# A change to a kernel

A Trainium2 kernel in raw Bass. Each change is traced through the code before it is run; then its result is given, and at the end why.

## The inputs

From the reference program:

~~~python
D_MODEL = 1024
BATCH = 1
SEQ = 512
DEPTH = 1
DEC_BATCH = 8
DEC_SEQ = 1
PAST_LEN = 2048
PAGE_SIZE = 128
D_CONV = 512
CONV_W = 3
N_HEADS = 8
KV_HEADS = 2
HPG = N_HEADS // KV_HEADS
HEAD_DIM = 64
D_ATTN = N_HEADS * HEAD_DIM
KV_ROW = 2 * KV_HEADS * HEAD_DIM
CMP_STRIDE = 16
CMP_RATIO = 2
CMP_BLK = CMP_STRIDE * CMP_RATIO
CMP_HID = 128
SEL_BLK = 64
TOP_N = 16
WINDOW = 512
N_BRANCH = 3
D_FF = 2816
ROPE_THETA = 10000.0
EPS = 1e-6
Q_BLK = 64
NEG = -1e30
BIG = 1e9
IN_SPLITS = (D_CONV, D_CONV, D_CONV, D_ATTN, KV_ROW, KV_ROW, KV_ROW, N_HEADS * N_BRANCH, 2 * D_MODEL)
N_IN = sum(IN_SPLITS)
kernel_name = 'macaron_shortconv_nsa_hybrid_step'
~~~

The reference program's inputs, by name, type and shape:

~~~text
x_prompt: float32 [1, 512, 1024]
x_sample: float32 [8, 1, 1024]
cache_cmp_kv: float32 [1, 160, 128, 2, 2, 64]
cache_sel_kv: float32 [1, 160, 128, 2, 2, 64]
state_win_kv: float32 [1, 8, 512, 2, 2, 64]
state_conv: float32 [1, 8, 2, 512]
page_table: int32 [8, 16]
norm_ffn1: float32 [1, 1024]
ffn1_w_gate: float32 [1, 1024, 2816]
ffn1_w_up: float32 [1, 1024, 2816]
ffn1_w_down: float32 [1, 2816, 1024]
norm_mix: float32 [1, 1024]
w_mix_in: float32 [1, 1024, 4888]
conv_w: float32 [1, 3, 512]
w_cmpk1: float32 [1, 2, 16, 64, 128]
w_cmpk2: float32 [1, 128, 64]
pe_cmpk: float32 [1, 32, 64]
w_cmpv1: float32 [1, 2, 16, 64, 128]
w_cmpv2: float32 [1, 128, 64]
pe_cmpv: float32 [1, 32, 64]
w_conv_out: float32 [1, 512, 1024]
w_attn_out: float32 [1, 512, 1024]
w_mix_out: float32 [1, 1024, 1024]
norm_ffn2: float32 [1, 1024]
ffn2_w_gate: float32 [1, 1024, 2816]
ffn2_w_up: float32 [1, 1024, 2816]
ffn2_w_down: float32 [1, 2816, 1024]
norm_final: float32 [1024]
~~~

## The kernel

This version passes the check below. Parts that the changes do not touch are left out, as marked.

~~~python
from contextlib import ExitStack
import numpy as np
import concourse.bass as bass
from concourse import mybir
F32 = mybir.dt.float32
F32R = mybir.dt.float32r
I32 = mybir.dt.int32
U32 = mybir.dt.uint32
ALU = mybir.AluOpType
ACT = mybir.ActivationFunctionType
AX = mybir.AxisListType
P = 128
D = 1024
SEQ = 512
DB = 8
T = SEQ + DB
HT = T // 2
DC = D // P
DFF = 2816
DFC = DFF // P
PAST = 2048
PAGE = 128
CH = 16
NCH = PAST // CH
NCMP = NCH - 1
PCH = SEQ // CH
PCMP = PCH - 1
HD = 64
NH = 8
KVH = 2
HPG = NH // KVH
ROW = 2 * KVH * HD
DCV = 512
NSEL = PAST // 64 + 1
TOP = 16
EPS = 1e-6
BIG = 1e9
NEG = -1e30
SCALE = HD ** -0.5
C_Q = 3 * DCV
C_KV = C_Q + NH * HD
C_GN = C_KV + 3 * ROW
C_GB = C_GN + NH * 3
QT = SEQ // P
WS = 4
KA = 12
KB = DFC - KA
FFN_UNITS = 2 * DFC + 2 * DC
# ... lines 49 to 52 left out
U_END = U_F2 + FFN_UNITS
# ... lines 54 to 57 left out
G_X = 0
G_ST = [DC, DC + 1 + FFN_UNITS, U_F2 + DC + 2]
OFF_F1, OFF_M, OFF_F2 = DC + 1, DC + 2, DC + 3
def phase_of(u):
    for base in (U_F1, U_F2):
        if base <= u < base + FFN_UNITS:
            v = u - base
            return DC if v < 24 else KA if v < 32 else DC if v < 52 else KB
    if U_M3 <= u < U_M4:
        return DC if (u - U_M3) % 8 < 4 else 4
    return DC
def group(u):
    return u + (OFF_F1 if u < U_M1 else OFF_M if u < U_F2 else OFF_F2)
def load_of(u):
    if u < U_M3:
        return u // 2, u % 2
    return L_M3 + (u - U_M3) // 2, (u - U_M3) % 2
def load_unit(n):
    return 2 * n if n < L_M3 else U_M3 + 2 * (n - L_M3)
def load_incs(n):
    if n in (L_M1 + 6, L_M1 + 7):
        return 32
    if L_M3 <= n < L_M4 and (n - L_M3) % 4 == 3:
        return 32
    return 16
def raw_count(n):
    return sum(load_incs(k) for k in range(n % 2, n + 1, 2))
def build(nc, a):
    with ExitStack() as ctx:
        base = 16512
        def at(name, off, shape, dt=F32):
            return nc.alloc_sbuf_tensor_at(name, shape, dt, offset=base + off)
        def sem(name):
            return ctx.enter_context(nc.semaphore(name))
        CHB = T * 4
        X0, W0, T0 = 0, 3 * DC * CHB, 3 * DC * CHB + 2 * 12288 + 2 * 24576
# ... lines 94 to 104 left out
        def small(name, shape, dt=F32):
            n = int(np.prod(shape[1:])) * 4
            t = at(name, o[0], shape, dt)
            o[0] += (n + 31) // 32 * 32
            return t
# ... lines 110 to 121 left out
        w2 = small("w2", [P, 2, HD])
        hpe = small("hpe", [P, 2])
# ... lines 124 to 131 left out
        mcs = small("mcs", [NCMP, NSEL])
# ... lines 133 to 136 left out
        kcP = small("kcP", [P, PCMP])
        vcP = small("vcP", [PCMP, P])
# ... lines 139 to 144 left out
        sst = small("sst", [64, 16])
        bump = small("bump", [P, 4])
        zz = small("zz", [P, 64], F32R)
        A0 = (o[0] + 31) // 32 * 32
        HB = KA * CHB
        hh = at("hh", A0, [P, KA, T], F32R)
        hl = at("hl", A0 + HB, [P, KA, T], F32R)
# ... lines 152 to 156 left out
        Q = at("Q", A0 + 8 * CHB, [P, 4, T])
# ... lines 158 to 164 left out
        XC = [at(f"XC{k}", X0 + 16384 * k, [NCH, CH, ROW]) for k in range(2)]
        XT = [at("XTk", X0 + 32768, [P, 8, 4, NCH]), at("XTv", A0, [P, 8, 4, NCH])]
# ... lines 167 to 169 left out
        SH = [at(f"SH{k}", T0 + 4096 + 2048 * k, [P, 4, NCMP]) for k in range(2)]
        per = at("per", T0 + 8192, [16, 2, P])
        pet = at("pet", T0 + 9216, [P, 2, 16])
        scr = at("scr", T0 + 10240, [DB, 2 * DCV])
        GB = [at(f"GB{k}", W0 + 16384 * k, [NCH, CH, ROW]) for k in range(2)]
        xcp = at("xcp", W0 + 43648, [PCH, CH, ROW])
        w1p = [at("w1pk", W0 + 60032, [P, 16, P]), at("w1pv", W0 + 32768, [P, 16, P])]
        NPS = PAST + 1 + SEQ + P
        ps = at("ps", W0 + 32768, [64, NPS])
        pst = at("pst", W0 + 43648, [P, 21, 64])
        sm = [at(f"sm{k}", W0 + 49152 + 5120 * k, [P, QT * (QT + 1) // 2 * P]) for k in range(2)]
        ptp = at("ptp", W0 + 59392, [P, QT, SEQ])
        kt = [at(f"kt{k}", W0 + 67584 + 2048 * k, [P, SEQ]) for k in range(2)]
        xtp = [at(f"xtp{k}", W0 + (40960, 68224)[k], [P, 8, KVH, PCH]) for k in range(2)]
        qp = at("qp", A0 + 12 * CHB, [P, DB, 72])
        wt = [at(f"wt{k}", T0 + 4096 * k, [P, 4, ROW]) for k in range(2)]
        qz = at("qz", T0 + 4 * CHB, [P, KVH, SEQ])
# ... lines 187 to 189 left out
        qps = [at(f"qps{k}", T0 + 7 * CHB + 1568 + 256 * k, [P, 64]) for k in range(2)]
        pcS = at("pcS", W0 + 49152, [NCMP, 16])
        scr16 = at("scr16", W0 + 49216, [16, NSEL])
        rk16 = at("rk16", W0 + 49376, [16, NSEL])
        cmp3 = at("cmp3", W0 + 59392, [16, NSEL, NSEL])
        eq3 = at("eq3", W0 + 49984, [16, NSEL, NSEL])
        tie3 = at("tie3", W0 + 54368, [16, NSEL, NSEL])
        sb64 = at("sb64", W0 + 49536, [64, NSEL])
        shp = [at(f"shp{k}", T0 + 10400 + 256 * k, [P, KVH * PCMP]) for k in range(2)]
        trow = at("trow", T0 + 4 * CHB, [10, DCV])
        gnT = at("gnT", T0 + 7 * CHB, [24, T])
        zr = at("zr", W0 + 71680, [P, SEQ], F32R)
        o64 = at("o64", T0 + 7 * CHB + 1024, [64, P])
        om = at("om", T0 + 7 * CHB + 1568, [64, P])
        oT64 = at("oT64", T0, [P, 64])
        oS = at("oS", T0 + 256, [P, 32])
        yr = [at(f"yr{k}", A0 + 4096 * k, [P, D]) for k in range(QT + 1)]
        bank = ctx.enter_context(nc.psum_tensor("bank", [P, 8, 512], F32))
        def acc(g):
            return bank[:, 2 * (g % WS):2 * (g % WS) + 2, 0:HT]
        def flat(g, n, p=P):
            return bank[0:p, 2 * (g % WS):2 * (g % WS) + 2, :].rearrange("p a b -> p (a b)")[:, 0:n]
        def two(t):
            return t.rearrange("p (a b) -> p a b", a=2)
        def halves(xt, s, bk):
            half = slice(HD * (s % 2), HD * (s % 2) + HD)
            dst = xt[half, s // 2 * 2:s // 2 * 2 + 2, :, :].rearrange("p s (b g) c -> p s b g c", g=KVH)
            for g in range(KVH):
                yield dst[:, :, :, g, :], bank[HD * g:HD * (g + 1), bk, :].rearrange("p (s b c) -> p s b c", s=2, b=2)
        gscr = nc.dram_tensor("gate_scratch", [DB, 24], F32, kind="Internal").ap()
# ... lines 220 to 232 left out
            sem, ("m_step", "kv_ready", "v_ready", "vch_done", "vcl_done", "gn_sig"))
        sc_ready = sem("sc_ready")
        tp_done, tp_ev = sem("tp_done"), sem("tp_emptied")
        out_s, win_s, gscr_s, g64_loaded, xcp_loaded, w1p_loaded, tie_loaded = map(
            sem, ("out_stored", "win_stored", "gate_scratch_stored", "g64_loaded", "xcp_loaded", "w1p_loaded", "tie_loaded"))
        cph_done, cph_act, cpo_done, cpo_ev = map(sem, ("cph_done", "cph_act", "cpo_done", "cpo_emptied"))
        qp_ready, scm_done, scs_ready, sc_nm, sc_exp, pcn_ready, pct_done, pcs_ready, imp_done, selb_ready, selx_done = map(
            sem, ("qp_ready", "score_cmp_done", "scs_ready", "sc_nm", "sc_exp", "pcn_ready", "pct_done", "pcs_ready",
                  "imp_done", "selb_ready", "selx_done"))
        s_step, qps_ready, kt_used, zz_ready = map(sem, ("s_step", "qps_ready", "kt_used", "zz_ready"))
# ... lines 243 to 247 left out
        keys_rd, sv_done, sv_rd, vn_done, o64_ready, o64_tp, os_hi = map(sem, ("keys_read", "sample_pv", "sample_pv_read", "vnew_done", "o64_ready", "o64_turned", "os_hi"))
# ... lines 249 to 253 left out
            def __init__(self, eng, s):
                self.eng, self.s, self.n, self.i, self.per = eng, s, 0, None, 0
            def did(self, ins):
                ins.then_inc(self.s, 1)
                self.n += 1
                return self.n
            def wait(self, n=None):
                n = self.n if n is None else n
                self.eng.wait_ge(self.s, n if self.i is None else n + self.i * self.per)
            def loop(self, i, per):
                self.i, self.per, self.first = i, per, self.n
            def end(self, times):
                assert self.n - self.first == self.per, (self.n - self.first, self.per)
                self.n = self.first + self.per * times
                self.i = None
        TB = 9
        TBS = TB + 40
        TBP = TBS + 3
        block = ctx.enter_context(nc.Block())
        @block.sync
        def _(sp):
            for r in range(8):
                sp.dma_start(ptab[r:P - 7 + r:8, :], a["page_table"].rearrange("b p -> p b"),
                             allow_slow_non_contiguous=True).then_inc(ptab_loaded, 16)
            sp.dma_start(sub[:, :], a["c_sub"]).then_inc(ptab_loaded, 16)
            sp.dma_start(ident[:, :], a["c_ident"]).then_inc(ident_loaded, 16)
            sp.dma_start(scr[:, :], a["state_conv"][0].rearrange("b k d -> b (k d)")).then_inc(cmpw_loaded, 16)
            for k, n in enumerate(("k", "v")):
                sp.dma_start(per[:, k, :], a[f"pe_cmp{n}"][0].rearrange("(j r) d -> j (r d)", r=2)).then_inc(cmpw_loaded, 16)
                sp.dma_start(w1[:, k, :, :], a[f"w_cmp{n}1"][0].rearrange("r s d h -> (r s d) h")
                             .rearrange("(j p) h -> p j h", p=P)).then_inc(cmpw_loaded, 16)
                sp.dma_start(w2[:, k, :], a[f"w_cmp{n}2"][0]).then_inc(cmpw_loaded, 16)
            for k, n in enumerate(("norm_ffn1", "norm_mix", "norm_ffn2", "norm_final")):
                src = a[n] if n == "norm_final" else a[n][0]
# ... lines 288 to 297 left out
            def slot_free(n, i=None, units=0):
                if n < 2 and i is None:
                    return
                u = load_unit(n - 1) if i is None else load_unit(n) - 2
                sp.wait_ge(lo_done, u if i is None else u + i * units)
# ... lines 303 to 320 left out
            def kview(w):
                return w.rearrange("(k p) n -> p k n", p=P)
# ... lines 323 to 326 left out
            for m in range(12):
# ... lines 328 to 336 left out
                else:
                    sp.dma_start(raw[s][:, 0:DC, 0:24], wm[:, :, C_GN:C_GB]).then_inc(raw_loaded[s], 16)
            sp.wait_ge(tp_ev, 4)
            for r, nm in enumerate(("cmp_kv_prompt", "sel_kv_prompt", "win_kv_prompt")):
                sp.dma_start(a[nm].rearrange("l b (t p) c h d -> p (l b t) (c h d)", p=P),
                             rows[:, :, r * ROW:(r + 1) * ROW]).then_inc(xcp_loaded if r == 0 else out_s, 16)
            sp.wait_ge(grp_done, group(U_M3 - 1) + 1)
            for k, n in enumerate(("k", "v")):
                sp.dma_start(w1p[k][:, :, :], a[f"w_cmp{n}1"][0].rearrange("r s d h -> (r s d) h")
                             .rearrange("(j p) h -> p j h", p=P)).then_inc(w1p_loaded, 16)
            sp.wait_ge(xcp_loaded, 16)
            sp.dma_start(xcp[:], a["cmp_kv_prompt"].rearrange("l b (t s) c h d -> (l b t) s (c h d)", s=CH))\
                .then_inc(xcp_loaded, 16)
            sp.wait_ge(tp_ev, 5)
            for r, nm in enumerate(("cmp_kv_sample", "sel_kv_sample")):
                sp.dma_start(a[nm].rearrange("l b t c h d -> (l b t) (c h d)"), srows[:, r * ROW:(r + 1) * ROW])\
                    .then_inc(out_s, 16)
            sp.dma_start(a["win_kv_sample"][0, :, SEQ - 1].rearrange("b c h d -> b (c h d)"), srows[:, 2 * ROW:3 * ROW])\
                .then_inc(win_s, 16)
            sp.wait_ge(tp_ev, 6)
            sp.dma_start(a["conv_prompt"][0, 0], trow[0:2, :]).then_inc(out_s, 16)
            sp.dma_start(a["conv_sample"][0, :, 1, :], trow[2:10, :]).then_inc(out_s, 16)
            sp.wait_ge(tp_ev, 7)
            sp.dma_start(gscr, gts[:, :]).then_inc(gscr_s, 16)
            sp.wait_ge(gscr_s, 16)
            sp.dma_start(g64[:, :], gscr.rearrange("b (h c) -> (b h) c", c=3)).then_inc(g64_loaded, 16)
            sp.wait_ge(tp_done, 9)
            sp.dma_start(tie3[:], a["c_tie"]).then_inc(tie_loaded, 16)
            sp.wait_ge(win_s, 32)
            wv = a["win_kv_sample"][0].rearrange("b (t p) c h d -> p b t (c h d)", p=P)
            for s in range(2):
                sp.dma_start(wt[s][:, :, :], wv[:, s, :, :]).then_inc(wt_loaded[s], 16)
            with sp.Fori(0, 3) as i:
                for s in range(2):
                    sp.wait_ge(tp_done, i * 10 + (TB + 5 * s + 5))
                    sp.dma_start(wt[s][:, :, :], wv[:, bass.ds(i * 2 + (2 + s), 1), :, :]
                                 .rearrange("p b t e -> p (b t) e")).then_inc(wt_loaded[s], 16)
            for s in range(2):
                sp.wait_ge(tp_done, TB + 30 + 5 * s + 5)
                sp.dma_start(wt[s][:, :, :], wv[:, s, :, :]).then_inc(wt_loaded[s], 16)
            with sp.Fori(0, 3) as i:
                for s in range(2):
# ... lines 379 to 384 left out
            def m3(i, n):
                def cols(w):
                    return w[:, :, 0:2 * P] if i is None else w[:, :, 2 * P:][:, :, bass.ds(i * (2 * P), 2 * P)]
                for m, w in enumerate((wm[:, :, C_GB:], wm[:, :, C_GB + D:], wc)):
                    src = cols(w)
                    slot_free(n + m, i, 8)
                    sp.dma_start(raw[(n + m) % 2][:, 0:DC if m < 2 else 4, :], src).then_inc(raw_loaded[(n + m) % 2], 16)
                s = (n + 3) % 2
                src = [cols(wa[g]) for g in range(KVH)]
                slot_free(n + 3, i, 8)
                for g in range(KVH):
                    sp.dma_start(raw[s][HD * g:HD * (g + 1), 0:4, :], src[g]).then_inc(raw_loaded[s], 16)
# ... lines 397 to 418 left out
            def gather(dst, which, b, s):
                pool.indirect_dma_start(dst[:].rearrange("p s e -> p (s e)"), None, caches[which],
                                        bass.IndirectOffsetOnAxis(idx[:, b:b + 1], 0)).then_inc(s, 16)
            def lo(u, i=None, per=0):
                n, half = load_of(u)
                k, c = phase_of(u), cols(u)
                pool.wait_ge(hi_done, u + 1 if i is None else i * per + (u + 1))
                w = u % WS
                pool.tensor_tensor(tile(wlo, w, k, u), raw_tile(u), tile(whi, w, k, u).bitcast(F32), ALU.subtract)\
                    .then_inc(lo_done, 1)
            def cols(u):
                return 24 if u == U_M3 - 1 else P
            def tile(t, w, k, u):
                v = t[:, w, 0:k, 0:cols(u)]
                return v.rearrange("p k (g d) -> p k g d", g=KVH) if U_M1 + 12 <= u < U_M1 + 16 else v
            def raw_tile(u):
                n, half = load_of(u)
                r = raw[n % 2][:, 0:phase_of(u), :]
                if U_M1 + 12 <= u < U_M1 + 16:
                    return r.rearrange("p k (g u d) -> p k g u d", g=KVH, u=2)[:, :, :, half, :]
                return r[:, :, half * P:half * P + cols(u)]
# ... lines 440 to 449 left out
            def ffn_lo(u0):
                for iters in (KA // 2, KB // 2):
                    first = 1 if u0 == 0 else 0
                    with pool.Fori(first, iters) as i:
                        for j in range(4):
                            lo(u0 + j, i, 4)
                    u0 += 4 * iters
                    with pool.Fori(0, 2) as i:
                        for j in range(4):
                            lo(u0 + j, i, 4)
                    u0 += 8
# ... lines 461 to 484 left out
        def _(act):
            def cols(u):
                return 24 if u == U_M3 - 1 else P
# ... lines 488 to 533 left out
            def split_x(k, c):
                act.activation(xh[:, c, :], xT[:, c, :], ACT.Copy, scale=gn4[:, k, c:c + 1]).then_inc(xh_done, 1)
# ... lines 536 to 539 left out
            def root(k):
                act.wait_ge(acc_free, G_ST[k] + 1)
                act.activation(tmp[5][:, :], tmp[5][:, :], ACT.Sqrt).then_inc(std_ready, 1)
# ... lines 543 to 585 left out
            for t in range(QT):
                act.wait_ge(tp_done, t + 1)
                act.activation(rows[:, t, :], bank[:, 2 * t:2 * t + 2, :].rearrange("p a b -> p (a b)")[:, 0:3 * ROW], ACT.Copy)\
                    .then_inc(tp_ev, 1)
            act.wait_ge(tp_done, 5)
            act.activation(srows[:, :], bank[0:DB, 0:2, :].rearrange("p a b -> p (a b)")[:, 0:3 * ROW], ACT.Copy).then_inc(tp_ev, 1)
            act.wait_ge(tp_done, 6)
            act.activation(trow[:, :], bank[0:10, 2, :], ACT.Copy).then_inc(tp_ev, 1)
            act.wait_ge(tp_done, 7)
            act.activation(gt[:, :, :].rearrange("p t e -> p (t e)"), bank[:, 3, 0:96], ACT.Copy).then_inc(gt_ready, 1)
            act.activation(gts[:, :], bank[0:DB, 3, 96:120], ACT.Copy).then_inc(tp_ev, 1)
            act.wait_ge(sc_nm, 1)
            act.activation(ps[:, PAST + 1 + SEQ:PAST + 1 + SEQ + NCMP], scs[:, 0:NCMP], ACT.Exp, bias=sst[:, 1:2], scale=SCALE,
                           accum_out=sst[:, 2:3]).then_inc(sc_exp, 1)
            for kk in range(2):
                act.wait_ge(tp_done, 8 + kk)
                for r in range(2):
                    for g in range(KVH):
                        src = bank[HD * g:HD * (g + 1), (4, 0)[kk], :].rearrange("p (s r c) -> p s r c", r=2, c=PCH)[:, :, r, :]
                        ins = act.activation(xtp[kk][HD * r:HD * (r + 1), :, g, :], src, ACT.Copy)
                ins.then_inc(tp_ev, 1)
            for kk in range(2):
                act.wait_ge(cph_done, kk + 1)
                act.activation(shp[kk][:, :], bank[:, 6 + kk, 0:KVH * PCMP], ACT.Silu, bias=hpe[:, kk:kk + 1]).then_inc(cph_act, 1)
            act.wait_ge(cpo_done, 1)
            act.activation(kcP[:, :], bank[:, 4, 0:PCMP], ACT.Copy).then_inc(cpo_ev, 1)
            act.wait_ge(cpo_done, 2)
            act.activation(vcP[:, :], bank[0:PCMP, 0, 0:P], ACT.Copy).then_inc(cpo_ev, 1)
            with act.Fori(0, DB // 2) as i:
                for q in range(10):
                    act.wait_ge(tp_done, i * 10 + (TB + q + 1))
                    act.wait_ge(kt_used, i * 10 + (q + 1))
                    act.activation(kt[q % 2][:, :], bank[:, 6 + q % 2, :], ACT.Copy).then_inc(tp_ev, 1)
            act.wait_ge(snm, 1)
            act.activation(ps[:, 0:PAST + 1], ps[:, 0:PAST + 1], ACT.Exp, bias=sst[:, 5:6], scale=SCALE,
                           accum_out=sst[:, 6:7]).then_inc(sexp, 1)
            act.wait_ge(snm, 2)
            act.activation(ps[:, PAST + 1:PAST + 1 + SEQ], bank[0:64, 4, :], ACT.Exp, bias=sst[:, 9:10], scale=SCALE,
                           accum_out=sst[:, 10:11]).then_inc(sexp, 1)
            for n, m in enumerate((8, 8, 5)):
                act.wait_ge(tp_done, TBS + n + 1)
                act.activation(pst[:, 8 * n:8 * n + m, :].rearrange("p s e -> p (s e)"), bank[:, (5, 4, 6)[n], 0:64 * m], ACT.Copy).then_inc(tp_ev, 1)
            def empty(b, j, nxt=0):
                t = [0, 1, 5, 9, 10, 14][b] + 18 * nxt
                if b:
                    act.wait_ge(pv_done, j * 6 + b)
                if b % 3 == 0:
                    act.wait_ge(tp_done, j * 18 + (TBP + t + 1))
                    act.activation(ptc[:, :], bank[0:PCMP, 4 + t % 2, :], ACT.Copy).then_inc(tp_ev, 1)
                    return
                for q in range(QT):
                    act.wait_ge(tp_done, j * 18 + (TBP + t + q + 1))
                    act.activation(ptp[:, 0:q + 1, q * P:(q + 1) * P],
                                   bank[:, 4 + (t + q) % 2, 0:(q + 1) * P].rearrange("p (k n) -> p k n", n=P), ACT.Copy)\
                        .then_inc(tp_ev, 1)
            def exps(b, j, nxt=0):
                if b % 3 == 0:
                    act.wait_ge(cmp_nm, j * 2 + (2 * nxt + b // 3 + 1))
                    act.activation(cm[b // 3][:], cm[b // 3][:], ACT.Exp, scale=SCALE).then_inc(cmp_exp, 1)
                    return
                n = b - 1 - b // 3
                act.wait_ge(big_nm, j * 4 + (4 * nxt + n + 1))
                for q in range(QT):
                    v = sm[n % 2][:, q * (q + 1) // 2 * P:(q + 1) * (q + 2) // 2 * P]
                    act.activation(v, v, ACT.Exp, bias=nmx[:, n % 2, q:q + 1], scale=SCALE,
                                   accum_out=lsm[:, n % 2, q:q + 1]).then_inc(big_exp, 1)
# ... lines 652 to 677 left out
            def m3(i):
                for k in range(8):
                    u = U_M3 + k
                    if i is not None:
                        hi(u + 4, i, 8)
                    else:
                        hi(u + 4 + 24 if k < 4 else U_M4 + k - 4)
                    if k < 4:
                        act.wait_ge(acc_free, (24 if i is None else i * 8) + (group(u) + 1))
                        act.activation(tmp[k][:, :], tmp[k][:, :], ACT.Sigmoid).then_inc(sig_done, 1)
# ... lines 688 to 709 left out
        def _(dve):
# ... lines 711 to 730 left out
            XL = (0, DC, 2 * DC)
# ... lines 732 to 750 left out
            def stats(k):
                g = G_ST[k]
                dve.wait_ge(grp_done, g + 1)
                ts(two(tmp[5][:, :]), acc(g), 1.0 / D, EPS, ALU.mult, ALU.add).then_inc(acc_free, 1)
                dve.wait_ge(std_ready, k + 1)
                dve.reciprocal(rr[:, :], tmp[5][:, :]).then_inc(r_ready, 1)
                dve.wait_ge(r_ready, k + 1)
# ... lines 758 to 795 left out
            def scaled(dst, t, p=P):
                g = group(U_M1 + t)
                dve.wait_ge(grp_done, g + 1)
                tt(two(dst), acc(g)[0:p], two(rr[0:p, :]), ALU.mult).then_inc(acc_free, 1)
                return g + 1
# ... lines 801 to 822 left out
                def tap(k):
                    return cw[:, k, c:c + 1]
# ... lines 825 to 847 left out
            st = Steps(dve, s_step)
            dve.wait_ge(tp_done, 7)
            st.did(dve.memset(qp[:, :, :], 0.0))
            ts(zz[:, :], tri[:, 0:64], 0.0, None, ALU.mult).then_inc(zz_ready, 1)
            ts(zr[:, :], tri[:, :], 0.0, None, ALU.mult).then_inc(zz_ready, 1)
            st.wait()
            for g in range(KVH):
                ins = dve.tensor_copy(qp[HD * g:HD * (g + 1), :, HPG * g:HPG * (g + 1)],
                                      Q[HD * g:HD * (g + 1), :, SEQ:T].rearrange("p j b -> p b j"))
            ins.then_inc(qp_ready, 1)
            dve.wait_ge(scm_done, 1)
            dve.tensor_copy(scs[:, 0:P + 1], bank[0:64, 5, 0:P + 1]).then_inc(scs_ready, 1)
            dve.wait_ge(scs_ready, 1)
            def neg_max(src, c, s, v):
                st.did(dve.tensor_reduce(sst[:, c:c + 1], src, AX.X, ALU.max, negate=True))
                st.wait()
                ts(sst[:, c + 1:c + 2], sst[:, c:c + 1], SCALE, None, ALU.mult).then_inc(s, 1)
# ... lines 865 to 868 left out
            pcmp = ps[:, PAST + 1 + SEQ:PAST + 1 + SEQ + NCMP]
            ts(pcmp, pcmp, sst[:, 3:4], None, ALU.mult).then_inc(pcn_ready, 1)
            dve.wait_ge(pct_done, 1)
            dve.tensor_reduce(pcS[:, :], bank[0:NCMP, 5, 0:64].rearrange("p (a h) -> p a h", h=HPG), AX.X, ALU.add)\
                .then_inc(pcs_ready, 1)
# ... lines 874 to 892 left out
            st.wait()
            ts(rk16[:, :], rk16[:, :], -NEG, None, ALU.mult).then_inc(selb_ready, 1)
            dve.wait_ge(out_s, 16 * 7)
            dve.memset(qz[:, :, :], 0.0).then_inc(o_lo, 1)
            dve.wait_ge(o_lo, 1)
            def queries(j, nxt=0):
                for g in range(KVH):
                    ins = dve.tensor_copy(qz[HD * g:HD * (g + 1), g, :],
                                          Q[HD * g:HD * (g + 1), bass.ds(j + nxt, 1), 0:SEQ].rearrange("p o t -> p (o t)"))
                ins.then_inc(qz_ready, 1)
            queries(0)
            for b in range(DB):
                if b >= 2:
                    dve.wait_ge(kt_used, 2 + 5 * (b - 1))
                dve.tensor_copy(qps[b % 2][:, :], qp[:, :, :].rearrange("p b c -> p (b c)")[:, 64 * b:64 * b + 64]).then_inc(qps_ready, 1)
            dve.wait_ge(gt_ready, 1)
            g0 = gt[:, :, :].rearrange("p t (h c) -> p t h c", c=3)[:, :, :, 0]
# ... lines 910 to 913 left out
            (tt(ps[:, 0:PAST].rearrange("p (s k c) -> p s k c", s=CH, c=4),
                      bank[0:64, 0:4, :].rearrange("p a b -> p (a b)").rearrange("p (s k c) -> p s k c", s=CH, c=4),
                sb64[:, 0:NSEL - 1].unsqueeze(1).unsqueeze(3).to_broadcast([64, CH, NSEL - 1, 4]), ALU.add).then_inc(keys_rd, 1))
            dve.wait_ge(keys_rd, 1)
            st.did(dve.tensor_copy(ps[:, PAST:PAST + 1], scs[:, P:P + 1]))
            st.wait()
# ... lines 920 to 982 left out
            def sampled(j, s):
                dve.wait_ge(sv_done, j * 2 + (s + 1))
                tt(om[:, :].rearrange("p (g d) -> p g d", g=KVH), bank[0:64, 7, 2 * P:3 * P].rearrange("p (g d) -> p g d", g=KVH),
                   dmask[:, bass.ds(j * 4 + 2 * s, 2)].unsqueeze(2).to_broadcast([64, KVH, HD]), ALU.mult).then_inc(sv_rd, 1)
                dve.wait_ge(sv_rd, j * 2 + (s + 2))
                pp.did(tt(o64[:, :], o64[:, :], om[:, :], ALU.add))
# ... lines 989 to 1068 left out
        def _(pe):
            def turn(dst, src):
                n = src.shape[0]
                return pe.transpose(dst, src, ident[0:n, 0:n])
# ... lines 1073 to 1130 left out
            def stats(k):
                g = G_ST[k]
                pe.wait_ge(ones_ready, 1)
                pe.wait_ge(ssq_ready, k + 1)
                pe.wait_ge(acc_free, g - WS + 1)
                for h in range(2):
                    ins = pe.matmul(acc(g)[:, h, :], ones[:, :], ssq[:, h * HT:(h + 1) * HT], start=True, stop=True)
                ins.then_inc(grp_done, 1)
            def unit(u, xhi, xlo, i=None, per=0, chunk0=0):
                g, k = group(u), phase_of(u)
                m = 24 if u == U_M3 - 1 else P
                pe.wait_ge(lo_done, u + 1 if i is None else i * per + (u + 1))
                pe.wait_ge(acc_free, g - WS + 1 if i is None else i * per + (g - WS + 1))
                for c in range(k):
                    for n, (w, x) in enumerate(((whi, xhi), (whi, xlo), (wlo, xhi))):
                        for h in range(2):
                            ins = pe.matmul(acc(g)[0:m, h, :], w[:, u % WS, c, 0:m], x[:, c, h * HT:(h + 1) * HT],
                                            start=(c == 0 and n == 0), stop=(c == k - 1 and n == 2))
                ins.then_inc(grp_done, 1)
# ... lines 1150 to 1174 left out
            def rows_of(bk, cols, p):
                v = bank[0:p, bk:bk + 2, :].rearrange("p a b -> p (a b)")
                for e, c in enumerate(order):
                    ins = turn(v[:, e * P:(e + 1) * P], kv[:, c, cols])
                ins.then_inc(tp_done, 1)
# ... lines 1180 to 1184 left out
            for c in range(4):
                ins = turn(bank[0:10, 2, c * P:(c + 1) * P], tail[:, c, :])
            ins.then_inc(tp_done, 1)
            pe.wait_ge(gn_sig, 1)
            for t in range(QT):
                turn(bank[:, 3, 24 * t:24 * t + 24], gnT[:, t * P:(t + 1) * P])
            turn(bank[0:DB, 3, 96:120], gnT[:, SEQ:T]).then_inc(tp_done, 1)
            pe.wait_ge(qp_ready, 1)
            pe.wait_ge(tp_ev, 3)
            qpf = qp[:, :, :].rearrange("p b c -> p (b c)")
            for b in range(DB):
                pe.matmul(bank[0:64, 5, 0:NCMP], qpf[:, 64 * b:64 * b + 64], kcS[:, b, :], start=(b == 0), stop=(b == DB - 1))
            for b in range(DB):
                ins = pe.matmul(bank[0:64, 5, P:P + 1], qpf[:, 64 * b:64 * b + 64], kv[:, 4, SEQ + b:SEQ + b + 1], start=(b == 0), stop=(b == DB - 1))
            ins.then_inc(scm_done, 1)
            pe.wait_ge(xcp_loaded, 32)
            pe.wait_ge(w1p_loaded, 32)
            for kk in range(2):
                pe.wait_ge(tp_ev, 5 if kk else 3)
                for s in range(CH):
                    ins = turn(bank[:, (4, 0)[kk], s * PCH:(s + 1) * PCH], xcp[:, s, kk * P:(kk + 1) * P])
                ins.then_inc(tp_done, 1)
            for kk in range(2):
                pe.wait_ge(tp_ev, 8 + kk)
                for r in range(2):
                    for s in range(8):
                        ins = pe.matmul(bank[:, 6 + kk, 0:KVH * PCMP].rearrange("p (g c) -> p g c", g=KVH), w1p[kk][:, 8 * r + s, :],
                                        xtp[kk][:, s, :, r:r + PCMP], start=(r + s == 0), stop=(r == 1 and s == 7))
                ins.then_inc(cph_done, 1)
            pe.wait_ge(pcn_ready, 1)
            turn(bank[0:NCMP, 5, 0:64], ps[:, PAST + 1 + SEQ:PAST + 1 + SEQ + NCMP]).then_inc(pct_done, 1)
            pe.wait_ge(cph_act, 1)
            for g in range(KVH):
                ins = pe.matmul(bank[HD * g:HD * (g + 1), 4, 0:PCMP], w2[:, 0, :], shp[0][:, g * PCMP:(g + 1) * PCMP], start=True, stop=True)
            ins.then_inc(cpo_done, 1)
            pe.wait_ge(cph_act, 2)
            for g in range(KVH):
                ins = pe.matmul(bank[0:PCMP, 0, g * HD:(g + 1) * HD], shp[1][:, g * PCMP:(g + 1) * PCMP], w2[:, 1, :], start=True, stop=True)
            ins.then_inc(cpo_done, 1)
            pe.wait_ge(pcs_ready, 1)
            pe.matmul(bank[0:16, 5, 0:NSEL], pcS[:, :], mcs[:, :], start=True, stop=True).then_inc(imp_done, 1)
            pe.wait_ge(cpo_ev, 2)
            pe.wait_ge(zz_ready, 2)
            for k in range(5):
                ins = pe.matmul(bank[0:64, k, :], zz[:, :], zr[:, :], start=True, stop=False)
            ins.then_inc(kt_used, 2)
            def turn_keys(q, i):
                s = q // 5
                if q % 5 == 0:
                    pe.wait_ge(gb_loaded[s], i * 16 + 16)
                if q % 5 == 4:
                    pe.wait_ge(wt_loaded[s], i * 16 + 16)
                pe.wait_ge(tp_ev, i * 10 + (TB + q - 1))
                for t in range(4):
                    src = wt[s][:, t, 0:P] if q % 5 == 4 else GB[s][:, 4 * (q % 5) + t, 0:P]
                    ins = turn(bank[:, 6 + q % 2, t * P:(t + 1) * P], src)
                ins.then_inc(tp_done, 1)
            def score_keys(q, i):
                if q % 5 == 0:
                    pe.wait_ge(qps_ready, i * 2 + (q // 5 + 1))
                pe.wait_ge(tp_ev, i * 10 + (TB + q + 1))
                pe.matmul(bank[0:64, q % 5, :], qps[q // 5][:, :], kt[q % 2][:, :], start=False, stop=False,
                          skip_group_check=True).then_inc(kt_used, 1)
            with pe.Fori(0, DB // 2) as i:
                turn_keys(0, i)
# ... lines 1250 to 1253 left out
            for k in range(5):
                pe.matmul(bank[0:64, k, :], zz[:, :], zr[:, :], start=False, stop=True)
            pe.wait_ge(selb_ready, 1)
            pe.matmul(bank[0:64, 5, 0:NSEL], e16[:, :], rk16[:, :], start=True, stop=True).then_inc(selx_done, 1)
            def scores(b, j, nxt=0):
                g = b // 3
                if b % 3 == 0:
                    if g or nxt:
                        pe.wait_ge(cmp_rd, j * 2 + (1 + nxt))
                        pe.wait_ge(sv_rd, j * 2 + (2 + nxt))
                    for q in range(QT):
                        ins = pe.matmul(bank[:, 7, q * PCMP:(q + 1) * PCMP], qz[:, g, q * P:(q + 1) * P], kcP[:, :], start=True, stop=True)
                    ins.then_inc(cmp_s, 1)
                    return
                n = b - 1 - g
                k = kv[:, 3 + b % 3, :]
                for q in range(QT):
                    if n or nxt:
                        pe.wait_ge(big_rd, j * 16 + (16 * nxt + 4 * n - 4 + q + 1))
                    pe.matmul(bank[:, q, 0:(q + 1) * P], qz[:, g, q * P:(q + 1) * P], k[:, 0:(q + 1) * P], start=True, stop=True)\
                        .then_inc(big_s, 1)
# ... lines 1275 to 1305 left out
            def sampled(j, s):
                pe.wait_ge(gb_loaded[s], j * 16 + 16 * 5)
                pe.wait_ge(wt_loaded[s], j * 16 + 16 * 5)
                pe.wait_ge(cmp_rd, j * 2 + (1 + s))
                pe.wait_ge(sv_rd, j * 2 + (s + 1))
                out = bank[0:64, 7, 2 * P:3 * P]
                for t in range(16):
                    pe.matmul(out, pst[:, t, :], GB[s][:, t, P:2 * P], start=(t == 0), stop=False)
                for t in range(4):
                    pe.matmul(out, pst[:, 16 + t, :], wt[s][:, t, P:2 * P], start=False, stop=False)
                pe.matmul(out, pst[0:NCMP, 20, :], vcS[:, bass.ds(j * 2 + s, 1), :].rearrange("p o e -> p (o e)"),
                          start=False, stop=True).then_inc(sv_done, 1)
# ... lines 1318 to 1331 left out
                        pe.matmul(bank[0:64, 7, 3 * P:4 * P], e8[:, :], srows[:, ROW + P:2 * ROW], start=True, stop=True)\
                            .then_inc(vn_done, 1)
            pe.wait_ge(qz_ready, 1)
            pe.wait_ge(tp_ev, TBS)
            scores(0, 0)
            pe.wait_ge(keys_rd, 1)
            scores(1, 0)
            pe.wait_ge(ps_ready, 1)
            for n, m in enumerate((8, 8, 5)):
                for s in range(8 * n, 8 * n + m):
                    c = s * P if s < 16 else PAST + 1 + (s - 16) * P
                    w = P if s < 20 else NCMP
                    ins = turn(bank[0:w, (5, 4, 6)[n], (s - 8 * n) * 64:(s - 8 * n + 1) * 64], ps[:, c:c + w])
                ins.then_inc(tp_done, 1)
            with pe.Fori(0, HPG - 1) as j:
                attend(j, False)
# ... lines 1348 to 1381 left out
_KV = (2, KVH, HD)
_OUTS = [('y_prompt', (1, SEQ, D)), ('y_sample', (DB, 1, D)), ('cmp_kv_prompt', (1, 1, SEQ) + _KV), ('sel_kv_prompt', (1, 1, SEQ) + _KV),
         ('win_kv_prompt', (1, 1, SEQ) + _KV), ('conv_prompt', (1, 1, 2, DCV)), ('cmp_kv_sample', (1, DB, 1) + _KV),
         ('sel_kv_sample', (1, DB, 1) + _KV), ('win_kv_sample', (1, DB, SEQ) + _KV), ('conv_sample', (1, DB, 2, DCV))]
def constants():
# ... lines 1387 to 1394 left out
    c["c_cs"] = np.stack([np.tile(cos, (4, 1)), np.concatenate([sin, -sin, sin, -sin])], 1)
# ... lines 1396 to 1414 left out
def kernel(**inputs):
# ... lines 1416 to 1421 left out
    for name, v in list(inputs.items()) + list(constants().items()):
        v = _np.ascontiguousarray(v)
        arrays[name] = v
        aps[name] = nc.dram_tensor(name, v.shape, _mybir.dt.from_np(v.dtype), kind="ExternalInput").ap()
    for name, shape in _OUTS:
        aps[name] = nc.dram_tensor(name, shape, _mybir.dt.float32, kind="ExternalOutput").ap()
# ... lines 1428 to 1431 left out
~~~

## The check

Each version is built for the chip and then run in the instruction-level simulator with its race detector on. The run must end, and the outputs must be finite and agree with the reference within bounds. A version can fail by a data race, a semaphore race, a deadlock, NaN or inf, wrong values, a read of memory that it has not written, or a refusal by the build. The simulator fills memory that was never written with NaN and refuses most reads of bytes that still belong to an earlier tile.

## Change 1, to the kernel above

~~~diff
--- before.py
+++ after.py
@@ -145,6 +145,8 @@
         sst = small("sst", [64, 16])
         bump = small("bump", [P, 4])
         zz = small("zz", [P, 64], F32R)
+        rk16 = small("rk16", [16, NSEL])
+        sb64 = small("sb64", [64, NSEL])
         A0 = (o[0] + 31) // 32 * 32
         HB = KA * CHB
         hh = at("hh", A0, [P, KA, T], F32R)
@@ -173,14 +175,14 @@
         scr = at("scr", T0 + 10240, [DB, 2 * DCV])
         GB = [at(f"GB{k}", W0 + 16384 * k, [NCH, CH, ROW]) for k in range(2)]
         xcp = at("xcp", W0 + 43648, [PCH, CH, ROW])
-        w1p = [at("w1pk", W0 + 60032, [P, 16, P]), at("w1pv", W0 + 32768, [P, 16, P])]
+        w1p = [at("w1pk", W0 + 60032, [P, 16, P]), at("w1pv", T0, [P, 16, P])]
         NPS = PAST + 1 + SEQ + P
         ps = at("ps", W0 + 32768, [64, NPS])
         pst = at("pst", W0 + 43648, [P, 21, 64])
         sm = [at(f"sm{k}", W0 + 49152 + 5120 * k, [P, QT * (QT + 1) // 2 * P]) for k in range(2)]
         ptp = at("ptp", W0 + 59392, [P, QT, SEQ])
-        kt = [at(f"kt{k}", W0 + 67584 + 2048 * k, [P, SEQ]) for k in range(2)]
-        xtp = [at(f"xtp{k}", W0 + (40960, 68224)[k], [P, 8, KVH, PCH]) for k in range(2)]
+        kt = [at(f"kt{k}", W0 + 68224 + 2048 * k, [P, SEQ]) for k in range(2)]
+        xtp = [at(f"xtp{k}", W0 + 68224 + 2048 * k, [P, 8, KVH, PCH]) for k in range(2)]
         qp = at("qp", A0 + 12 * CHB, [P, DB, 72])
         wt = [at(f"wt{k}", T0 + 4096 * k, [P, 4, ROW]) for k in range(2)]
         qz = at("qz", T0 + 4 * CHB, [P, KVH, SEQ])
@@ -190,15 +192,13 @@
         qps = [at(f"qps{k}", T0 + 7 * CHB + 1568 + 256 * k, [P, 64]) for k in range(2)]
         pcS = at("pcS", W0 + 49152, [NCMP, 16])
         scr16 = at("scr16", W0 + 49216, [16, NSEL])
-        rk16 = at("rk16", W0 + 49376, [16, NSEL])
         cmp3 = at("cmp3", W0 + 59392, [16, NSEL, NSEL])
         eq3 = at("eq3", W0 + 49984, [16, NSEL, NSEL])
         tie3 = at("tie3", W0 + 54368, [16, NSEL, NSEL])
-        sb64 = at("sb64", W0 + 49536, [64, NSEL])
-        shp = [at(f"shp{k}", T0 + 10400 + 256 * k, [P, KVH * PCMP]) for k in range(2)]
+        shp = [at(f"shp{k}", T0 + 7 * CHB + 512 * k, [P, KVH * PCMP]) for k in range(2)]
         trow = at("trow", T0 + 4 * CHB, [10, DCV])
         gnT = at("gnT", T0 + 7 * CHB, [24, T])
-        zr = at("zr", W0 + 71680, [P, SEQ], F32R)
+        zr = at("zr", T0 + 6 * CHB, [P, SEQ], F32R)
         o64 = at("o64", T0 + 7 * CHB + 1024, [64, P])
         om = at("om", T0 + 7 * CHB + 1568, [64, P])
         oT64 = at("oT64", T0, [P, 64])
@@ -233,8 +233,9 @@
             sem, ("m_step", "kv_ready", "v_ready", "vch_done", "vcl_done", "gn_sig"))
         sc_ready = sem("sc_ready")
         tp_done, tp_ev = sem("tp_done"), sem("tp_emptied")
-        out_s, win_s, gscr_s, g64_loaded, xcp_loaded, w1p_loaded, tie_loaded = map(
-            sem, ("out_stored", "win_stored", "gate_scratch_stored", "g64_loaded", "xcp_loaded", "w1p_loaded", "tie_loaded"))
+        out_s, win_s, gscr_s, g64_loaded, xcp_loaded, tie_loaded = map(
+            sem, ("out_stored", "win_stored", "gate_scratch_stored", "g64_loaded", "xcp_loaded", "tie_loaded"))
+        w1p_loaded = [sem("w1pk_loaded"), sem("w1pv_loaded")]
         cph_done, cph_act, cpo_done, cpo_ev = map(sem, ("cph_done", "cph_act", "cpo_done", "cpo_emptied"))
         qp_ready, scm_done, scs_ready, sc_nm, sc_exp, pcn_ready, pct_done, pcs_ready, imp_done, selb_ready, selx_done = map(
             sem, ("qp_ready", "score_cmp_done", "scs_ready", "sc_nm", "sc_exp", "pcn_ready", "pct_done", "pcs_ready",
@@ -266,8 +267,9 @@
                 assert self.n - self.first == self.per, (self.n - self.first, self.per)
                 self.n = self.first + self.per * times
                 self.i = None
-        TB = 9
-        TBS = TB + 40
+        TB = 7
+        TBC = TB + 40
+        TBS = TBC + 2
         TBP = TBS + 3
         block = ctx.enter_context(nc.Block())
         @block.sync
@@ -341,12 +343,7 @@
                 sp.dma_start(a[nm].rearrange("l b (t p) c h d -> p (l b t) (c h d)", p=P),
                              rows[:, :, r * ROW:(r + 1) * ROW]).then_inc(xcp_loaded if r == 0 else out_s, 16)
             sp.wait_ge(grp_done, group(U_M3 - 1) + 1)
-            for k, n in enumerate(("k", "v")):
-                sp.dma_start(w1p[k][:, :, :], a[f"w_cmp{n}1"][0].rearrange("r s d h -> (r s d) h")
-                             .rearrange("(j p) h -> p j h", p=P)).then_inc(w1p_loaded, 16)
-            sp.wait_ge(xcp_loaded, 16)
-            sp.dma_start(xcp[:], a["cmp_kv_prompt"].rearrange("l b (t s) c h d -> (l b t) s (c h d)", s=CH))\
-                .then_inc(xcp_loaded, 16)
+            sp.dma_start(tie3[:], a["c_tie"]).then_inc(tie_loaded, 16)
             sp.wait_ge(tp_ev, 5)
             for r, nm in enumerate(("cmp_kv_sample", "sel_kv_sample")):
                 sp.dma_start(a[nm].rearrange("l b t c h d -> (l b t) (c h d)"), srows[:, r * ROW:(r + 1) * ROW])\
@@ -360,19 +357,25 @@
             sp.dma_start(gscr, gts[:, :]).then_inc(gscr_s, 16)
             sp.wait_ge(gscr_s, 16)
             sp.dma_start(g64[:, :], gscr.rearrange("b (h c) -> (b h) c", c=3)).then_inc(g64_loaded, 16)
-            sp.wait_ge(tp_done, 9)
-            sp.dma_start(tie3[:], a["c_tie"]).then_inc(tie_loaded, 16)
             sp.wait_ge(win_s, 32)
             wv = a["win_kv_sample"][0].rearrange("b (t p) c h d -> p b t (c h d)", p=P)
             for s in range(2):
                 sp.dma_start(wt[s][:, :, :], wv[:, s, :, :]).then_inc(wt_loaded[s], 16)
+            w1v = [a[f"w_cmp{n}1"][0].rearrange("r s d h -> (r s d) h").rearrange("(j p) h -> p j h", p=P) for n in ("k", "v")]
+            sp.wait_ge(selb_ready, 1)
+            sp.wait_ge(xcp_loaded, 16)
+            sp.dma_start(xcp[:], a["cmp_kv_prompt"].rearrange("l b (t s) c h d -> (l b t) s (c h d)", s=CH))\
+                .then_inc(xcp_loaded, 16)
+            sp.dma_start(w1p[0][:, :, :], w1v[0]).then_inc(w1p_loaded[0], 16)
             with sp.Fori(0, 3) as i:
                 for s in range(2):
                     sp.wait_ge(tp_done, i * 10 + (TB + 5 * s + 5))
                     sp.dma_start(wt[s][:, :, :], wv[:, bass.ds(i * 2 + (2 + s), 1), :, :]
                                  .rearrange("p b t e -> p (b t) e")).then_inc(wt_loaded[s], 16)
+            sp.wait_ge(tp_done, TBC)
+            sp.dma_start(w1p[1][:, :, :], w1v[1]).then_inc(w1p_loaded[1], 16)
+            sp.wait_ge(cph_done, 2)
             for s in range(2):
-                sp.wait_ge(tp_done, TB + 30 + 5 * s + 5)
                 sp.dma_start(wt[s][:, :, :], wv[:, s, :, :]).then_inc(wt_loaded[s], 16)
             with sp.Fori(0, 3) as i:
                 for s in range(2):
@@ -597,31 +600,31 @@
             act.wait_ge(sc_nm, 1)
             act.activation(ps[:, PAST + 1 + SEQ:PAST + 1 + SEQ + NCMP], scs[:, 0:NCMP], ACT.Exp, bias=sst[:, 1:2], scale=SCALE,
                            accum_out=sst[:, 2:3]).then_inc(sc_exp, 1)
-            for kk in range(2):
-                act.wait_ge(tp_done, 8 + kk)
-                for r in range(2):
-                    for g in range(KVH):
-                        src = bank[HD * g:HD * (g + 1), (4, 0)[kk], :].rearrange("p (s r c) -> p s r c", r=2, c=PCH)[:, :, r, :]
-                        ins = act.activation(xtp[kk][HD * r:HD * (r + 1), :, g, :], src, ACT.Copy)
-                ins.then_inc(tp_ev, 1)
-            for kk in range(2):
-                act.wait_ge(cph_done, kk + 1)
-                act.activation(shp[kk][:, :], bank[:, 6 + kk, 0:KVH * PCMP], ACT.Silu, bias=hpe[:, kk:kk + 1]).then_inc(cph_act, 1)
-            act.wait_ge(cpo_done, 1)
-            act.activation(kcP[:, :], bank[:, 4, 0:PCMP], ACT.Copy).then_inc(cpo_ev, 1)
-            act.wait_ge(cpo_done, 2)
-            act.activation(vcP[:, :], bank[0:PCMP, 0, 0:P], ACT.Copy).then_inc(cpo_ev, 1)
             with act.Fori(0, DB // 2) as i:
                 for q in range(10):
                     act.wait_ge(tp_done, i * 10 + (TB + q + 1))
                     act.wait_ge(kt_used, i * 10 + (q + 1))
                     act.activation(kt[q % 2][:, :], bank[:, 6 + q % 2, :], ACT.Copy).then_inc(tp_ev, 1)
+            for kk in range(2):
+                act.wait_ge(tp_done, TBC + kk + 1)
+                for r in range(2):
+                    for g in range(KVH):
+                        src = bank[HD * g:HD * (g + 1), 6 + kk, :].rearrange("p (s r c) -> p s r c", r=2, c=PCH)[:, :, r, :]
+                        ins = act.activation(xtp[kk][HD * r:HD * (r + 1), :, g, :], src, ACT.Copy)
+                ins.then_inc(tp_ev, 1)
             act.wait_ge(snm, 1)
             act.activation(ps[:, 0:PAST + 1], ps[:, 0:PAST + 1], ACT.Exp, bias=sst[:, 5:6], scale=SCALE,
                            accum_out=sst[:, 6:7]).then_inc(sexp, 1)
             act.wait_ge(snm, 2)
             act.activation(ps[:, PAST + 1:PAST + 1 + SEQ], bank[0:64, 4, :], ACT.Exp, bias=sst[:, 9:10], scale=SCALE,
                            accum_out=sst[:, 10:11]).then_inc(sexp, 1)
+            for kk in range(2):
+                act.wait_ge(cph_done, kk + 1)
+                act.activation(shp[kk][:, :], bank[:, 5 + kk, 0:KVH * PCMP], ACT.Silu, bias=hpe[:, kk:kk + 1]).then_inc(cph_act, 1)
+            act.wait_ge(cpo_done, 1)
+            act.activation(kcP[:, :], bank[:, 7, 0:PCMP], ACT.Copy).then_inc(cpo_ev, 1)
+            act.wait_ge(cpo_done, 2)
+            act.activation(vcP[:, :], bank[0:PCMP, 5, P:2 * P], ACT.Copy).then_inc(cpo_ev, 1)
             for n, m in enumerate((8, 8, 5)):
                 act.wait_ge(tp_done, TBS + n + 1)
                 act.activation(pst[:, 8 * n:8 * n + m, :].rearrange("p s e -> p (s e)"), bank[:, (5, 4, 6)[n], 0:64 * m], ACT.Copy).then_inc(tp_ev, 1)
@@ -855,6 +858,9 @@
                 ins = dve.tensor_copy(qp[HD * g:HD * (g + 1), :, HPG * g:HPG * (g + 1)],
                                       Q[HD * g:HD * (g + 1), :, SEQ:T].rearrange("p j b -> p b j"))
             ins.then_inc(qp_ready, 1)
+            dve.wait_ge(qp_ready, 1)
+            for b in range(2):
+                dve.tensor_copy(qps[b][:, :], qp[:, :, :].rearrange("p b c -> p (b c)")[:, 64 * b:64 * b + 64]).then_inc(qps_ready, 1)
             dve.wait_ge(scm_done, 1)
             dve.tensor_copy(scs[:, 0:P + 1], bank[0:64, 5, 0:P + 1]).then_inc(scs_ready, 1)
             dve.wait_ge(scs_ready, 1)
@@ -901,9 +907,8 @@
                                           Q[HD * g:HD * (g + 1), bass.ds(j + nxt, 1), 0:SEQ].rearrange("p o t -> p (o t)"))
                 ins.then_inc(qz_ready, 1)
             queries(0)
-            for b in range(DB):
-                if b >= 2:
-                    dve.wait_ge(kt_used, 2 + 5 * (b - 1))
+            for b in range(2, DB):
+                dve.wait_ge(kt_used, 2 + 5 * (b - 1))
                 dve.tensor_copy(qps[b % 2][:, :], qp[:, :, :].rearrange("p b c -> p (b c)")[:, 64 * b:64 * b + 64]).then_inc(qps_ready, 1)
             dve.wait_ge(gt_ready, 1)
             g0 = gt[:, :, :].rearrange("p t (h c) -> p t h c", c=3)[:, :, :, 0]
@@ -1197,37 +1202,15 @@
             for b in range(DB):
                 ins = pe.matmul(bank[0:64, 5, P:P + 1], qpf[:, 64 * b:64 * b + 64], kv[:, 4, SEQ + b:SEQ + b + 1], start=(b == 0), stop=(b == DB - 1))
             ins.then_inc(scm_done, 1)
-            pe.wait_ge(xcp_loaded, 32)
-            pe.wait_ge(w1p_loaded, 32)
-            for kk in range(2):
-                pe.wait_ge(tp_ev, 5 if kk else 3)
-                for s in range(CH):
-                    ins = turn(bank[:, (4, 0)[kk], s * PCH:(s + 1) * PCH], xcp[:, s, kk * P:(kk + 1) * P])
-                ins.then_inc(tp_done, 1)
-            for kk in range(2):
-                pe.wait_ge(tp_ev, 8 + kk)
-                for r in range(2):
-                    for s in range(8):
-                        ins = pe.matmul(bank[:, 6 + kk, 0:KVH * PCMP].rearrange("p (g c) -> p g c", g=KVH), w1p[kk][:, 8 * r + s, :],
-                                        xtp[kk][:, s, :, r:r + PCMP], start=(r + s == 0), stop=(r == 1 and s == 7))
-                ins.then_inc(cph_done, 1)
-            pe.wait_ge(pcn_ready, 1)
-            turn(bank[0:NCMP, 5, 0:64], ps[:, PAST + 1 + SEQ:PAST + 1 + SEQ + NCMP]).then_inc(pct_done, 1)
-            pe.wait_ge(cph_act, 1)
-            for g in range(KVH):
-                ins = pe.matmul(bank[HD * g:HD * (g + 1), 4, 0:PCMP], w2[:, 0, :], shp[0][:, g * PCMP:(g + 1) * PCMP], start=True, stop=True)
-            ins.then_inc(cpo_done, 1)
-            pe.wait_ge(cph_act, 2)
-            for g in range(KVH):
-                ins = pe.matmul(bank[0:PCMP, 0, g * HD:(g + 1) * HD], shp[1][:, g * PCMP:(g + 1) * PCMP], w2[:, 1, :], start=True, stop=True)
-            ins.then_inc(cpo_done, 1)
-            pe.wait_ge(pcs_ready, 1)
-            pe.matmul(bank[0:16, 5, 0:NSEL], pcS[:, :], mcs[:, :], start=True, stop=True).then_inc(imp_done, 1)
-            pe.wait_ge(cpo_ev, 2)
             pe.wait_ge(zz_ready, 2)
+            pe.wait_ge(tp_ev, TB)
             for k in range(5):
                 ins = pe.matmul(bank[0:64, k, :], zz[:, :], zr[:, :], start=True, stop=False)
             ins.then_inc(kt_used, 2)
+            pe.wait_ge(pcn_ready, 1)
+            turn(bank[0:NCMP, 5, 0:64], ps[:, PAST + 1 + SEQ:PAST + 1 + SEQ + NCMP]).then_inc(pct_done, 1)
+            pe.wait_ge(pcs_ready, 1)
+            pe.matmul(bank[0:16, 5, 0:NSEL], pcS[:, :], mcs[:, :], start=True, stop=True).then_inc(imp_done, 1)
             def turn_keys(q, i):
                 s = q // 5
                 if q % 5 == 0:
@@ -1255,6 +1238,30 @@
                 pe.matmul(bank[0:64, k, :], zz[:, :], zr[:, :], start=False, stop=True)
             pe.wait_ge(selb_ready, 1)
             pe.matmul(bank[0:64, 5, 0:NSEL], e16[:, :], rk16[:, :], start=True, stop=True).then_inc(selx_done, 1)
+            pe.wait_ge(xcp_loaded, 32)
+            for kk in range(2):
+                pe.wait_ge(tp_ev, TBC - 1 + kk)
+                for s in range(CH):
+                    ins = turn(bank[:, 6 + kk, s * PCH:(s + 1) * PCH], xcp[:, s, kk * P:(kk + 1) * P])
+                ins.then_inc(tp_done, 1)
+            for kk in range(2):
+                pe.wait_ge(tp_ev, TBC + kk + 1)
+                pe.wait_ge(w1p_loaded[kk], 16)
+                if kk == 0:
+                    pe.wait_ge(keys_rd, 1)
+                for r in range(2):
+                    for s in range(8):
+                        ins = pe.matmul(bank[:, 5 + kk, 0:KVH * PCMP].rearrange("p (g c) -> p g c", g=KVH), w1p[kk][:, 8 * r + s, :],
+                                        xtp[kk][:, s, :, r:r + PCMP], start=(r + s == 0), stop=(r == 1 and s == 7))
+                ins.then_inc(cph_done, 1)
+            pe.wait_ge(cph_act, 1)
+            for g in range(KVH):
+                ins = pe.matmul(bank[HD * g:HD * (g + 1), 7, 0:PCMP], w2[:, 0, :], shp[0][:, g * PCMP:(g + 1) * PCMP], start=True, stop=True)
+            ins.then_inc(cpo_done, 1)
+            pe.wait_ge(cph_act, 2)
+            for g in range(KVH):
+                ins = pe.matmul(bank[0:PCMP, 5, P + g * HD:P + (g + 1) * HD], shp[1][:, g * PCMP:(g + 1) * PCMP], w2[:, 1, :], start=True, stop=True)
+            ins.then_inc(cpo_done, 1)
             def scores(b, j, nxt=0):
                 g = b // 3
                 if b % 3 == 0:
@@ -1332,7 +1339,7 @@
                         pe.matmul(bank[0:64, 7, 3 * P:4 * P], e8[:, :], srows[:, ROW + P:2 * ROW], start=True, stop=True)\
                             .then_inc(vn_done, 1)
             pe.wait_ge(qz_ready, 1)
-            pe.wait_ge(tp_ev, TBS)
+            pe.wait_ge(cpo_ev, 2)
             scores(0, 0)
             pe.wait_ge(keys_rd, 1)
             scores(1, 0)
~~~

### Trace

1. Hunks in order.
 - `rk16`, `sb64` become `small` buffers, so A0 rises.
 - `w1pv` goes to T0; `kt` and `xtp` to W0+68224; `shp` to T0+7*CHB; `zr` to T0+6*CHB.
 - `w1p_loaded` becomes two semaphores; TB is 7, TBC 47, TBS 49, TBP 52.
 - Sync: `tie3` loads early; `xcp` and `w1pk` after `selb_ready`; `w1pv` after `tp_done` 47; the V-side `wt` after `cph_done` 2.
 - ScalarE: the xtp copies follow the key loop; Silu, kcP and vcP follow the sample exps, in banks 5, 6, 7.
 - VectorE: two `qps` copies move up.
 - TensorE: the zz fill moves up; prompt compression moves behind the key loop; `scores(0, 0)` waits on `cpo_ev` 2.

2. Offsets. CHB = 520*4 = 2080, and T0 = W0+73728. The two smalls take 33*4 = 132 bytes each, padded to 160, so A0 rises by 320 bytes. The small list is partly left out, so no total can be formed; the growth is small. `w1pv` is 16*128*4 = 8192, T0..8192, the exact span of `wt[0]` and `wt[1]`. `qz` is T0+8320..12416, `zr` 12480..14528, `shp` 14560..14808 and 15072..15320, `o64` 15584..16096, `qps` 16128..16640. `xtp` and `kt` both take W0+68224..72320, past `w1pk` (60032..68224) and below T0. None of these collide except the intended pairs.

3. Does `w1pv` overwrite keys still being turned? Key turns increment `tp_done` from 7 to 47, one each. `sp.wait_ge(tp_done, TBC)` needs all forty; the next increment, 48, comes only later on the same in-order TensorE. The last K-side `wt` load was consumed behind its `wt_loaded` wait. The V reload waits `cph_done` 2, which follows the last matmul on `w1p[1]`. Per slot the loads still number one, three, then the fifth, matching `sampled`'s `16 * 5`. Closed.

4. `tie3` at W0+54368..58724 loads after `grp_done` reaches the end of unit U_M3-1. The earlier code put `xcp` over those bytes and `w1pk` just above them behind that same count, so what matters is the consumers: every unit up to there has finished its matmuls, and each pool write of wlo precedes its matmul through `lo_done`. The weight units U_M3 onward are issued in m3, partly unseen. VectorE reads `tie3` before `rk16` is finished. Then `xcp` (43648..60032) covers pcS, scr16, eq3, tie3 and a little of cmp3, and `w1pk` the rest of cmp3. The final `ts(rk16...)` has `st.wait()` ahead of it and raises `selb_ready`; pcS's TensorE reader is covered by `imp_done`, on which the ranking rests. rk16 and sb64, which live longer, have left that area. The load is ordered.

5. Is there a cycle through `selb_ready`? SyncE first issues both `wt` loads, the stores and `tie3`, then waits. VectorE reaches `selb_ready` from pcn, pct, pcs and imp. TensorE now issues pct and imp before the key loop and needs `zz_ready` 2 and `tp_ev` 7 first; ScalarE supplies `tp_ev` 7 from the gts copy, before waiting `sc_nm`. VectorE raised `zz_ready` before `scm_done`. The printed stores for `out_s` 112 are issued ahead of the SyncE wait, and that VectorE wait comes after `selb_ready`. No loop.

6. zz fill. Banks 0..4 are overwritten after `tp_ev` 7: rows used banks 0..7, srows 0..1, trow 2, gates 3, and all are evacuated by then. The gt copy of bank 3 precedes gts on ScalarE's strict FIFO. `zr` is written by VectorE after `tp_done` 7 and read again by the closing zz matmuls; nothing printed writes 12480..14528 between. `scr` (to 14336) belonged to the start. Lines 187 to 189 are left out and may name other T0 buffers.

7. `qps` early: `dve.wait_ge(qp_ready, 1)` covers the read after write; the bytes were gnT's, whose TensorE reads finished at `tp_done` 7. Counts: two up front, then b=2 waits `kt_used` 7, which is fill 2 plus five scores of slot 0; b=7 waits 32, being 2 plus thirty scores. TensorE asks for i*2+q//5+1, up to 8. These agree.

8. Key loop counters. First trip: q=0 waits `tp_ev` 6, q=1 waits 7, and ScalarE's q=0 waits `tp_done` 8 and `kt_used` 1, with 2 present. Middle trip i=2, q=5: `tp_done` 33, `tp_ev` 33 at scoring. Last: q=9, i=3 gives 47. Then xcp turns: bank 6 waits `tp_ev` 46 (q=8 evacuated), bank 7 waits 47. ScalarE waits 48 and 49 before xtp; those counts follow all score matmuls, so writing xtp over kt is safe.

9. Compression banks. kk=0 writes bank 5 after `tp_ev` 48, `w1p_loaded[0]` 16 and `keys_rd` 1. Could sb64 still be read out of bank 5? The `keys_rd` instruction takes sb64 as an input, so the copy precedes it, though its line is left out. kk=1 writes bank 6 after `tp_ev` 49, when xtp[0] has left it. kcP goes to bank 7 after `cph_act` 1, with bank 7 already read at 49. Its two groups sit in different quadrants. vcP goes to bank 5 columns 128..255 after `cph_act` 2, so ScalarE no longer reads bank 5. The Trainium skill's page on PSUM says start clears only written-bits over the bank and quadrants, not data; neither group accumulates further, so the two starts are harmless.

10. Does the moved ScalarE block deadlock? ScalarE waits `snm` 1 and 2 before Silu. Those depend on VectorE reading scores, which needs the closing zz matmuls and `selx_done`; TensorE issues both before compression. TensorE then stops at `cph_act` 1 until ScalarE finishes the sample exps. Nothing printed in VectorE's path waits on cpo. It progresses.

11. Tail. `scores(0, 0)` writes bank 7 and reads kcP after `cpo_ev` 2; `scores(1, 0)` waits `keys_rd` before banks 0..3. The ps turns raise `tp_done` to 50, 51, 52 = TBP, writing bank 5 after vcP's evacuation and bank 4 after `ps_ready`. pst (43648..49024) overwrites xcp after those turns; ptp overwrites w1pk only after later turns. shp is read before `cpo_done`, ahead of any prompt attention.

12. Operands: transposes of 32-row xcp, fp32 copies from PSUM by ScalarE, and SBUF-only DMAs are legal. Every moved buffer is written under its new place before its first read.

13. No printed line shows a fault. The riskiest access is `xcp` landing over the selection scratch, closed by `sp.wait_ge(selb_ready, 1)` with `rk16` and `sb64` moved away; next is `w1pv` over `wt`, closed by `sp.wait_ge(tp_done, TBC)` and `sp.wait_ge(cph_done, 2)`. Residual doubt lies in unseen T0 buffers, pool waits and the space total. The forecast is that the version passes.

Verdict before the run: it passes the check (chance of passing: 80 in 100).

### Result

The version passed the check.

## Why change 1 passed

A near version failed with a data race:

~~~text
PsumBankConflict: PSUM bank conflict (core 0): PE WRITE(bank) and the earlier Activation READ(bank) both use PSUM bank 0, partitions 0-31, and nothing orders them: the earlier instruction is Activation instruction #231 and engine PE is only synchronized with Activation instructions through #229.
Prior Instruction I-1322 : ACT Activation wait:S[tp_done]>=5 out=[dt.float32@srows_68_set:[[768, 8], [1, 768]]] in=[dt.float32@bank_set:[[4096, 8], [1, 768]], 0, 1, 0] func=ActivationFunctionType.Copy  update:S[tp_emptied]++1
[cut]
~~~

From that version to this one:

~~~diff
--- before.py
+++ after.py
@@ -1204,4 +1204,5 @@
             ins.then_inc(scm_done, 1)
             pe.wait_ge(zz_ready, 2)
+            pe.wait_ge(tp_ev, TB)
             for k in range(5):
                 ins = pe.matmul(bank[0:64, k, :], zz[:, :], zr[:, :], start=True, stop=False)
~~~

The easiest place to break is the `zz` fill, which now runs before the key loop and starts groups in banks 0 to 4. ScalarE has just been emptying those banks: `rows` from banks 0 to 7, `srows` from 0 and 1, `trow` from 2, `gt` and `gts` from 3. In the kernel before the change the fill stood behind `pe.wait_ge(cpo_ev, 2)`, an increment made by ScalarE after all those copies. The change moves the fill away from that wait and puts `pe.wait_ge(tp_ev, TB)` there, with TB = 7. The seventh increment is on the `gts` copy, the last of them on a strict FIFO engine.

The near version lacks only that line. `zz_ready` does not replace it: VectorE raises it after `tp_done` 7, which TensorE itself increments. TensorE's last wait on ScalarE was then `tp_ev` 3. The message agrees: TensorE is synchronized through #229, and the `srows` copy, which makes `tp_emptied` 5, is #231, two later. The writer is given only as PE WRITE(bank) in bank 0; it is likely the fill with k = 0.

The deciding rule, from the skill page on PSUM and from the message, is that two engines may not touch one bank and quadrant unordered.

On a chip. No chip run of this version is shown, and a pass in the simulator leaves that open.

The trace in hindsight. The forecast was right. Step 6 decided it: "Banks 0..4 are overwritten after `tp_ev` 7", with the earlier readers listed bank by bank. The near version's message confirms that a wait past `tp_ev` 3 is needed, to 5 for bank 0; by the code the `gts` copy in bank 3 raises that to 7. Step 13 ranked `xcp` and `w1pv` as the riskiest accesses instead, though step 6 had closed the fill. Step 9 rested on a left-out line for the copy into `sb64`, step 4 on the unseen m3 and ranking lines, and step 6 left open names in the missing T0 declarations. The pass settles for the simulator the doubts about those T0 buffers, the pool waits and the space total.

To carry over. When a PSUM write is moved ahead of a block that is taken from its front, list the last reader of each bank it writes and check that the writing engine is still ordered after that reader, as by a wait on that reader's own increment or on one made by a later compute instruction of the same engine. A wait met by the reader's producer, such as `zz_ready` behind `tp_done`, does not order the reader.
